# A change to a kernel

A Trainium2 kernel in Tile for eight cores. Each change is traced through the code before it is run; then its result is given, and at the end why.

## The inputs

From the reference program:

~~~python
D_MODEL = 1024
BATCH = 1
SEQ = 256
DEPTH = 1
DEC_BATCH = 1
DEC_SEQ = 1024
PAST_LEN = 128
N_ATT_HEADS = 16
N_KV_GROUPS = 4
ATT_HEAD_DIM = D_MODEL // N_ATT_HEADS
ATT_WIDTH = N_ATT_HEADS * ATT_HEAD_DIM
KV_WIDTH = N_KV_GROUPS * ATT_HEAD_DIM
WINDOW = 128
BLOCK = 128
N_MLSTM_HEADS = 4
MLSTM_WIDTH = D_MODEL
MLSTM_HEAD_DIM = MLSTM_WIDTH // N_MLSTM_HEADS
CHUNK = 128
FORGET_BIAS = 3.0
D_FF = 2816
CONV_WIDTH = 3
EPS = 1e-6
SPLIT_SIZES = (ATT_WIDTH, KV_WIDTH, KV_WIDTH,
               MLSTM_WIDTH, MLSTM_WIDTH, MLSTM_WIDTH, MLSTM_WIDTH,
               2 * N_MLSTM_HEADS, 2 * N_MLSTM_HEADS, 2 * D_MODEL)
IN_WIDTH = int(sum(SPLIT_SIZES))
SPLIT_POINTS = tuple(int(c) for c in np.cumsum(SPLIT_SIZES)[:-1])
kernel_name = "hybrid_bidir_mlstm_swa_encoder"
F32 = jnp.float32
_drawn_inputs = setup_float32
def setup_float32(seed: int = 0) -> dict:
    key = jax.random.key(0)
    ks = jax.random.split(key, 20)
    nrm = lambda k, shape, s: jax.random.normal(k, shape, F32) * s
    gain = lambda k, n: 1.0 + nrm(k, (DEPTH, n), 0.05)
    return {
        "x_prompt": nrm(ks[0], (BATCH, SEQ, D_MODEL), 1.0),
        "x_sample": nrm(ks[1], (DEC_BATCH, DEC_SEQ, D_MODEL), 1.0),
        "pre_mix_norm": gain(ks[2], D_MODEL),
        "w_in": nrm(ks[3], (DEPTH, D_MODEL, IN_WIDTH), D_MODEL ** -0.5),
        "b_in": nrm(ks[4], (DEPTH, IN_WIDTH), 0.02),
        "attn_sink": nrm(ks[5], (DEPTH, N_ATT_HEADS), 0.5),
        "mlstm_norm": gain(ks[6], MLSTM_WIDTH),
        "w_att_branch": nrm(ks[7], (DEPTH, ATT_WIDTH, D_MODEL), ATT_WIDTH ** -0.5),
        "w_mlstm_branch": nrm(ks[8], (DEPTH, MLSTM_WIDTH, D_MODEL), MLSTM_WIDTH ** -0.5),
        "w_out": nrm(ks[9], (DEPTH, D_MODEL, D_MODEL), D_MODEL ** -0.5),
        "post_mix_norm": gain(ks[10], D_MODEL),
        "pre_ffn_norm": gain(ks[11], D_MODEL),
        "w_ffn_up": nrm(ks[12], (DEPTH, D_MODEL, 2 * D_FF), D_MODEL ** -0.5),
        "ffn_conv_w": nrm(ks[13], (DEPTH, CONV_WIDTH, D_FF), CONV_WIDTH ** -0.5),
        "ffn_conv_b": nrm(ks[14], (DEPTH, D_FF), 0.02),
        "w_ffn_down": nrm(ks[15], (DEPTH, D_FF, D_MODEL), D_FF ** -0.5),
        "post_ffn_norm": gain(ks[16], D_MODEL),
    }
def setup_float32(seed=0):
    import zlib
    import numpy as np
    out = dict(_drawn_inputs(seed))
    spreads = {}
    factors = {'attn_sink': 7.523, 'ffn_conv_b': 4.97}
    for name, (base, spread) in spreads.items():
        noise = np.random.default_rng([zlib.crc32(name.encode()), seed]).standard_normal(out[name].shape)
        drawn = base * np.exp(spread * noise) if base else spread * noise
        out[name] = __import__('jax').numpy.asarray(drawn.astype(out[name].dtype))
    for name, factor in factors.items():
        out[name] = (out[name] * factor).astype(out[name].dtype)
    return out
def setup_inputs():
    return {k: jnp.asarray(v).astype(jnp.bfloat16) for k, v in setup_float32(0).items()}
~~~

## The kernel

This version passes the check below. Parts that the changes do not touch are left out, as marked.

~~~python
import numpy as np
import ml_dtypes
import concourse.bass as bass
from concourse import mybir
from concourse.replica_groups import get_cc_xor_peer_info, get_hbm_peer
BF = mybir.dt.bfloat16
F32 = mybir.dt.float32
ACTF = mybir.ActivationFunctionType
ALU = mybir.AluOpType
AX = mybir.AxisListType
EPS = 1e-6
BIG = 1e30
D, FF = 1024, 2816
O_AQ, O_AK, O_AV, O_MQ, O_MK, O_MV, O_MO, O_IF, O_G = 0, 1024, 1280, 1536, 2560, 3584, 4608, 5632, 5648
def input_shard_spec():
    return {}
def _consts():
    p = np.arange(128)
    eye = np.eye(128)
    ij = np.concatenate([eye, eye[:, ::-1]], axis=1).astype(ml_dtypes.bfloat16)
    dist = np.full((128, 4, 128), BIG)
    q, k = p[:, None], p[None, :]
# ... lines 23 to 44 left out
def kernel(tc, ins, outs):
# ... lines 46 to 51 left out
    W = {k: ins[k] for k in ins}
# ... lines 53 to 59 left out
    with ExitStack() as es:
        pool = es.enter_context(tc.sbuf_pool(name="pool", bufs=1))
        wk = es.enter_context(tc.sbuf_pool(name="wk", bufs=2))
        ring1 = es.enter_context(tc.sbuf_pool(name="ring1", bufs=5))
        esP, esA, esM = ExitStack(), ExitStack(), ExitStack()
        ps = esP.enter_context(tc.psum_pool(name="ps", bufs=1))
        pa = esA.enter_context(tc.sbuf_pool(name="pa", bufs=1, reuse_waits="tile"))
        def T(shape, dt=BF, name=None):
            return pool.tile(shape, dt, name=name)
        def TA(shape, dt=BF, name=None):
            return pa.tile(shape, dt, name=name)
        def pmm():
            return ps.tile([128, 512], F32, name="mm", tag="mm", bufs=2)
        def psc():
            return ps.tile([128, 512], F32, name="sc", tag="sc", bufs=2)
        def ptr():
            return ps.tile([128, 1024], BF, name="tr", tag="tr", bufs=2)
        def pacc():
            return ps.tile([128, 512], F32, name="acc", tag="acc", bufs=2)
        def mm(out, pairs):
            n = len(pairs)
            for i, (l, r) in enumerate(pairs):
                nc.tensor.matmul(out, lhsT=l, rhs=r, start=(i == 0), stop=(i == n - 1))
        def wch(ring=None):
            return (ring or ring1).tile([128, 8, 1024], BF, name="wch", tag="wch")
# ... lines 85 to 87 left out
        r_g = T([128, 16], F32, "r_g")
        yrA = T([128, 8, 168], BF, "yrA")
        yrM = T([128, 8, 168], BF, "yrM")
        def wslice(off, mul, n):
            return w_in[:, bass.ds(off + b * mul, n)].rearrange("(k p) c -> p k c", p=128)
        def kp(ap):
            return ap.rearrange("(k p) c -> p k c", p=128)
# ... lines 95 to 142 left out
        S = pid
# ... lines 144 to 178 left out
        def rms_rows(x, np_, col, out, act_sqrt=True):
            junk = wk.tile([128, 1024], BF, name="junk", tag="junk", bufs=1)
            nc.scalar.activation(junk[0:np_, :], x, ACTF.Square, accum_out=ss[0:np_, col:col + 1])
            st = wk.tile([128, 2], F32, name="st", tag="st")
            if act_sqrt:
                nc.scalar.activation(st[0:np_, 0:1], ss[0:np_, col:col + 1], ACTF.Sqrt, scale=1.0 / D, bias=epsc[0:np_, :])
                nc.vector.reciprocal(st[0:np_, 1:2], st[0:np_, 0:1])
            else:
                nc.gpsimd.tensor_scalar(st[0:np_, 0:1], ss[0:np_, col:col + 1], 1.0 / D, EPS, op0=ALU.mult, op1=ALU.add)
                nc.gpsimd.tensor_tensor(st[0:np_, 1:2], st[0:np_, 0:1], half_c[0:np_, :], op=ALU.pow)
            nc.vector.scalar_tensor_tensor(out, x, st[0:np_, 1:2], wbc[0:np_, :], op0=ALU.mult, op1=ALU.mult)
        def warm_pe(n, c=512):
            pd = pmm()
            for _ in range(n):
                nc.tensor.matmul(pd[:, 0:c], lhsT=zer[:, 0:128], rhs=zer[:, 0:c], start=True, stop=True)
        hs, sts = {}, {}
        def t_sq(i):
            x = xt[i]
            st = sts[i] = wk.tile([128, 4], F32, name="st", tag="st")
            junk = wk.tile([128, 1024], BF, name="junk", tag="junk", bufs=1)
            if i == 0:
                nc.scalar.activation(junk[:, 0:512], x[:, 0:512], ACTF.Square, accum_out=st[:, 2:3])
                nc.vector.tensor_tensor_reduce(out=junk[:, 512:1024], in0=x[:, 512:1024], in1=x[:, 512:1024], scale=1.0, scalar=0.0,
                                               op0=ALU.mult, op1=ALU.add, accum_out=st[:, 3:4])
                nc.vector.tensor_tensor(ss[:, 0:1], st[:, 2:3], st[:, 3:4], op=ALU.add)
            else:
                nc.scalar.activation(junk[:], x, ACTF.Square, accum_out=ss[:, i:i + 1])
            nc.scalar.activation(st[:, 0:1], ss[:, i:i + 1], ACTF.Sqrt, scale=1.0 / D, bias=epsc[:])
        def t_xw(i, eng):
            if i in (2, 3):
                hs[i] = (ysM, ysA)[i - 2][:].rearrange("p s c -> p (s c)")[:, 0:1024]
            else:
                hs[i] = wk.tile([128, 1024], BF, name="h", tag="h")[:]
            eng.tensor_tensor(hs[i], xt[i], wbc[:], op=ALU.mult)
        def t_h(i):
            st, h = sts[i], hs[i]
            nc.vector.reciprocal(st[:, 1:2], st[:, 0:1])
            pts = []
            for z in range(2):
                zs = slice(z * 512, z * 512 + 512)
                nc.vector.tensor_scalar(h[:, zs], h[:, zs], st[:, 1:2], None, op0=ALU.mult)
                pt = ptr()
                for k in range(4 * z, 4 * z + 4):
                    nc.tensor.transpose(pt[:, (k % 4) * 128:(k % 4 + 1) * 128], h[:, k * 128:(k + 1) * 128], perm[:])
                pts.append(pt[:, 0:512].rearrange("p (k t) -> p k t", k=4))
            hs[i] = pts
        def t_ev(i):
            nc.scalar.copy(hT[:, 0:4, i * 128:(i + 1) * 128], hs[i][0])
            nc.vector.tensor_copy(hT[:, 4:8, i * 128:(i + 1) * 128], hs[i][1])
        pgv = {}
        def t_mv(i):
            pg = pgv[i] = pmm()
            mm(pg[:, 0:256], [(hT[:, k, i * 128:(i + 1) * 128], wA[:, k, 0:256]) for k in range(8)])
        def t_mve(i):
            nc.vector.tensor_tensor(v[:, i, 0:256], pgv[i][:, 0:256], bbc[:, 0:256], op=ALU.add)
        def t_ai(i):
            pg = pgv[10 + i] = psc()
            mm(pg[:, 0:80], [(hT[:, k, i * 128:(i + 1) * 128], wA[:, k, 256:336]) for k in range(8)])
        def t_aie(i):
            pg = pgv[10 + i]
            nc.vector.tensor_tensor(av[:, i, :], pg[:, 0:64], bbc[:, 256:320], op=ALU.add)
            nc.vector.tensor_tensor(gall[:, i, :], pg[:, 64:80], bbc[:, 320:336], op=ALU.add)
        def proj1(dst, w, c, scale, bc, c0, dve=False):
            pg = pmm()
            mm(pg[:, 0:320], [(w[:, k, c:c + 128], hT[:, k, c0:c0 + 320]) for k in range(8)])
            if dve:
                nc.vector.tensor_scalar(dst[:, c0:c0 + 320], pg[:, 0:320], scale, bcol[:, bc:bc + 1], op0=ALU.mult, op1=ALU.add)
            else:
                nc.scalar.activation(dst[:, c0:c0 + 320], pg[:, 0:320], ACTF.Identity, bias=bcol[:, bc:bc + 1], scale=scale)
# ... lines 248 to 253 left out
        def per_core_cols():
            pt = ptr()
            nc.tensor.transpose(pt[:, 0:9], prow[0:9, :], I_b[0:9, 0:9])
            nc.vector.tensor_scalar(bcol[:, 0:2], pt[:, 0:2], -0.125, None, op0=ALU.mult)
            nc.vector.tensor_copy(bcol[:, 2:4], pt[:, 2:4])
            nc.vector.tensor_scalar(bcol[:, 4:6], pt[:, 4:6], 0.0625, None, op0=ALU.mult)
            nc.vector.tensor_copy(bcol[:, 6:7], pt[:, 6:7])
            nc.vector.tensor_scalar(bcol[:, 7:9], pt[:, 7:9], 16.0, None, op0=ALU.mult)
            nc.gpsimd.tensor_copy(wA[:, :, 400:464], wA[:, :, 336:400])
        def p_ak(c0):
            pg = pmm()
            mm(pg[:, 0:320], [(wA[:, k, 336:464], hT[:, k, c0:c0 + 320]) for k in range(8)])
            for z in range(2):
                zp = slice(z * 64, z * 64 + 64)
                if c0:
                    nc.vector.tensor_scalar(akZ[zp, z, c0:c0 + 320], pg[zp, 0:320], bcol[zp, 6:7], None, op0=ALU.add)
                else:
                    nc.scalar.activation(akZ[zp, z, c0:c0 + 320], pg[zp, 0:320], ACTF.Identity, bias=bcol[zp, 6:7])
        def p_aq(j, c0):
            proj1(aqT[:, j, :], wA, 464 + 128 * j, -0.125, j, c0, c0 > 0)
# ... lines 274 to 290 left out
        def g0():
            for c, e in enumerate((a * 4 + b, (1 - a) * 4 + b, a * 4 + b + 8, (1 - a) * 4 + b + 8)):
                nc.vector.tensor_copy(gsel[:, c, :].unsqueeze(2), gall[:, :, bass.ds(e, 1)])
            nc.vector.tensor_scalar(fx[:, 0, :], gsel[:, 2:4, :].rearrange("p c i -> p (c i)"), 3.0, None, op0=ALU.add)
            nc.scalar.activation(fx[:, 1, :], fx[:, 0, :], ACTF.Abs)
            nc.scalar.activation(fx[:, 2, :], fx[:, 1, :], ACTF.Exp, scale=-1.0)
            nc.scalar.activation(fx[:, 3, :], fx[:, 2, :], ACTF.Ln, bias=1.0)
            nc.vector.scalar_tensor_tensor(lf[:], fx[:, 0, :], 0.0, fx[:, 3, :], op0=ALU.min, op1=ALU.subtract)
            nc.scalar.activation(fx[:, 2, 0:1], fx[:, 3, 0:1], ACTF.Exp)
        E_ = mybir.EngineType
# ... lines 301 to 310 left out
            t_sq(2)
            t_mv(0)
            t_ev(1)
            t_xw(3, nc.vector)
            t_xw(4, nc.gpsimd)
            t_h(2)
            t_mve(0)
            t_sq(3)
            t_mv(1)
            t_ev(2)
            t_h(3)
            t_mve(1)
            t_sq(4)
            t_mv(2)
            t_ai(0)
            t_ev(3)
            t_ai(1)
            t_h(4)
            t_aie(0)
            t_mve(2)
            t_aie(1)
            t_mv(3)
            t_ev(4)
            t_ai(2)
            per_core_cols()
            p_ak(0)
            t_mve(3)
            t_aie(2)
        p_aq(0, 0)
        t_mv(4)
        t_mve(4)
        p_aq(1, 0)
        for i in (3, 4):
            t_ai(i)
            t_aie(i)
        g0()
        p_ak(320)
        nc.gpsimd.memset(ysA[:], 0.0)
        nc.gpsimd.memset(ysM[:], 0.0)
        nsink = T([128, 4], F32, "nsink")
        nc.gpsimd.tensor_scalar(nsink[:], sink16[:], -1.0, None, op0=ALU.mult)
        Dh = TA([128, 4, 512], F32, "Dh")
        for r in range(4):
            nc.gpsimd.tensor_scalar(Dh[:, r, :], dist, tab[:, r:r + 1], None, op0=ALU.mult)
        cf = TA([128, 384], F32, "cf")
        nc.gpsimd.tensor_copy(cf[:, 0:256], cb[:, 512:768])
        nc.gpsimd.tensor_copy(cf[:, 256:384], ij[:, 128:256])
        nc.gpsimd.tensor_copy(I_f32[:], ij[:, 0:128])
        triU, triD, J_f = cf[:, 0:128], cf[:, 128:256], cf[:, 256:384]
        I_f = I_f32[:]
        s_att = TA([128, 640], BF, "s_att")
        s4 = s_att[:, 0:512].rearrange("p (z c) -> p z c", z=2)
        nc.gpsimd.tensor_copy(s4[:, :, 0:128], akZ[:, :, 0:128])
        nc.gpsimd.tensor_copy(s4[:, :, 128:256], akZ[:, :, 512:640])
        nc.gpsimd.tensor_copy(s_att[:, 512:576], av[:, 0, :])
        nc.gpsimd.tensor_copy(s_att[:, 576:640], av[:, 4, :])
        oR = [None, None]
        esC = ExitStack()
        cc = esC.enter_context(tc.collective(
            replica_groups=G8,
            shared_outs=[r_att[:], r_k[:], r_v[:], r_g[:], yrA[:], yrM[:]],
            sems=6))
        def pair_send(sem, sends):
            for arm in tc.SwitchCoreId([mybir.EngineType.Pool], n=128):
                pr = get_hbm_peer(arm.pa)
                to = dict(pid=pr.peer_pid, routing_id=pr.peer_routing_id, dma_engine_mask=pr.peer_dma_mask)
                for dst, src in sends:
                    cc.remote_dma(dst, src, remote_sem=cc.sems[sem], **to)
            cc.wait_inc(cc.sems[sem], 16 * len(sends), acquire=[d for d, _ in sends])
        p_aq(0, 320)
        p_aq(1, 320)
        def chunk(src3, ring=None):
            t = wch(ring)
            nc.sync.dma_start(out=t[:], in_=src3)
            return t
        wg = [chunk(kp(w_in[:, O_G + 1024 * j:O_G + 1024 * (j + 1)])) for j in range(2)]
        gt = T([128, 16, 168], BF, "gt")
        xTo = T([128, 8, 168], BF, "xTo")
        hTo = T([128, 8, 168], BF, "hTo")
        pcol = T([128, 128], F32, "pcol")
        pcb = T([128, 8], BF, "pcb")
        bgh = T([128, 16], F32, "bgh")
        mA = T([128, 8, 168], BF, "mA")
        def f_mo(i):
            pg = pmm()
            mm(pg[:, 0:256], [(hT[:, k, i * 128:(i + 1) * 128], wA[:, k, 720:976]) for k in range(8)] + [(oneb8[:], bbc[:, 336:592])])
            th = wk.tile([128, 256], F32, name="oth", tag="oth")
            nc.scalar.activation(th[:], pg[:, 0:256], ACTF.Tanh, scale=0.5)
            nc.gpsimd.tensor_scalar(og[:, i, :], th[:], 0.5, 0.5, op0=ALU.mult, op1=ALU.add)
        def f_own(h):
            idm = I_b[0:84, 0:84] if h == 0 else J_b[0:84, 44:128]
            hh = wk.tile([128, 1024], BF, name="hh", tag="h")
            rms_rows(xo[h][0:84, :], 84, 5 + h, hh[0:84, :], act_sqrt=False)
            for src, dst in ((xo[h], xTo), (hh, hTo)):
                pt = ptr()
                for k in range(8):
                    nc.tensor.transpose(pt[:, k * 84:(k + 1) * 84], src[0:84, k * 128:(k + 1) * 128], idm)
                nc.vector.tensor_copy(dst[:, :, h * 84:(h + 1) * 84], pt[:, 0:672].rearrange("p (k t) -> p k t", k=8))
            for c in (h * 84, h * 84 + 18):
                nc.gpsimd.tensor_scalar(xTo[:, :, c:c + 1], xTo[:, :, c:c + 1], mL, None, op0=ALU.mult)
        def f_pst():
            pt = ptr()
            nc.tensor.transpose(pt[:, 0:128], pst, I_b)
            nc.vector.tensor_copy(pcol[:], pt[:, 0:128])
            nc.gpsimd.tensor_copy(pcb[:], pcol[:, 24:32])
            nc.gpsimd.tensor_scalar(bgh[:], pcol[:, 0:16], 0.5, None, op0=ALU.mult)
        def f_gate(m):
            pg = pmm()
            w = wg[m // 8]
            mm(pg[:, 0:168], [(w[:, k, (m % 8) * 128:(m % 8 + 1) * 128], hTo[:, k, :]) for k in range(8)])
            th = wk.tile([128, 168], BF, name="gth", tag="gth")
            nc.scalar.activation(th[:], pg[:, 0:168], ACTF.Tanh, scale=0.5, bias=bgh[:, m:m + 1])
            nc.gpsimd.tensor_scalar(gt[:, m, :], th[:], 0.5, 0.5, op0=ALU.mult, op1=ALU.add)
        def ymov(yr, kt, h0, h1):
            bb, j = kt // 2, kt % 2
            return yr[:, 2 * bb + h0:2 * bb + h1, j * 84:(j + 1) * 84]
        def f_wa(m):
            pg = pmm()
            mm(pg[:, 0:168].rearrange("p (a c) -> p a c", a=2), [(wts['wa'][:, k, m * 128:(m + 1) * 128], ymov(yrA, k, 0, 2)) for k in range(8)])
            nc.vector.tensor_tensor(mA[:, m, :], pg[:, 0:168], gt[:, m, :], op=ALU.mult)
        def g1():
            pg = pacc()
            nc.tensor.matmul(pg[:, 0:5], lhsT=triU, rhs=lf[:, 0:5], start=True, stop=True)
            nc.tensor.matmul(pg[:, 5:10], lhsT=triD, rhs=lf[:, 5:10], start=True, stop=True)
            nc.tensor.matmul(pg[:, 16:26], lhsT=ones_f[:], rhs=lf[:], start=True, stop=True)
            nc.vector.tensor_copy(tot[:], pg[:, 16:26])
            nc.vector.memset(pre[:], 0.0)
            for i in (2, 3, 4):
                nc.gpsimd.tensor_tensor(pre[:, i:i + 1], pre[:, i - 1:i], tot[:, i - 1:i], op=ALU.add)
            for i in (3, 2, 1):
                nc.vector.tensor_tensor(pre[:, 5 + i:6 + i], pre[:, 6 + i:7 + i], tot[:, 6 + i:7 + i], op=ALU.add)
            nc.vector.tensor_tensor(Bc[:], pg[:, 0:10], pre[:], op=ALU.add)
            nc.vector.tensor_tensor(u[:], gsel[:, 0:2, :].rearrange("p c i -> p (c i)"), Bc[:], op=ALU.subtract)
        def g2():
            pu = pacc()
            nc.tensor.transpose(pu[0:5, 0:128], u[:, 0:5], I_f)
            nc.tensor.transpose(pu[0:5, 128:256], u[:, 5:10], J_f)
            nc.vector.tensor_copy(ur[0:5, :], pu[0:5, 0:256])
            for d in range(2):
                nc.vector.tensor_tensor_scan(scn[0:5, d * 128:(d + 1) * 128], ur[0:5, d * 128:(d + 1) * 128], ur[0:5, d * 128:(d + 1) * 128],
                                             -BIG, op0=ALU.max, op1=ALU.max)
                nc.vector.tensor_scalar(dg[0:5, d * 5:d * 5 + 5], I_f[0:5, 0:5], scn[0:5, d * 128 + 127:d * 128 + 128], None, op0=ALU.mult)
            nc.vector.tensor_copy(scd[:, ::-1], scn[:, 128:256])
        def g3():
            pb = pacc()
            nc.tensor.matmul(pb[:, 0:10], lhsT=ones_f[:], rhs=dg[:], start=True, stop=True)
            nc.tensor.matmul(pb[:, 10:15], lhsT=scn[:, 0:128], rhs=I_b[:, 0:5], start=True, stop=True)
            nc.tensor.matmul(pb[:, 15:20], lhsT=scd[:], rhs=I_b[:, 0:5], start=True, stop=True)
            nc.vector.tensor_copy(bm[:], pb[:, 0:20])
            nc.vector.memset(cu[:], 0.0)
            nc.vector.memset(sg[:], 0.0)
            for i in (2, 3, 4):
                nc.vector.tensor_tensor(cu[:, i:i + 1], cu[:, i - 1:i], bm[:, i - 1:i], op=ALU.max)
            nc.gpsimd.tensor_copy(sg[:, 0:5], u[:, 0:5])
            nc.gpsimd.tensor_copy(sg[:, 5:6], tot[:, 0:1])
            nc.gpsimd.tensor_tensor(sg[:, 6:7], pre[:, 4:5], tot[:, 4:5], op=ALU.add)
            nc.vector.tensor_tensor(sg[:, 7:8], cu[:, 0:1], bm[:, 0:1], op=ALU.max)
            nc.vector.tensor_tensor(sg[:, 8:9], cu[:, 4:5], bm[:, 4:5], op=ALU.max)
        def f_kx():
            pair_send(1, [(r_k[:], kT[:].rearrange("p j t -> p (j t)")), (r_v[:], v[:].rearrange("p i e -> p (i e)"))])
        def f_gx():
            pair_send(2, [(r_g[:], sg[:])])
        pair_send(0, [(r_att[:], s_att[:])])
        fillers = []
        F = fillers.append
        def fk(j, c0):
            return lambda: proj1(kT[:, j, :], wB, 128 * j, 0.0625, 4 + j, c0, j == 0)
        def fq(j, c0):
            return lambda: proj1(mqT[:, j, :], wB, 256 + 128 * j, 1.0, 2 + j, c0)
        F(fk(0, 0)); F(g1); F(fk(0, 320)); F(fk(1, 0)); F(g2); F(fk(1, 320)); F(f_kx)
        F(fq(0, 0)); F(g3); F(f_gx); F(fq(0, 320)); F(fq(1, 0)); F(fq(1, 320))
        F(f_pst)
        F(lambda: f_own(0))
        F(lambda: f_own(1))
        wts = {}
        F(lambda: wts.update(wa=chunk(kp(W["w_att_branch"][0]))))
        for i in range(5):
            F(lambda i=i: f_mo(i))
        F(lambda: wts.update(wm=chunk(kp(W["w_mlstm_branch"][0])), wo=chunk(kp(W["w_out"][0]))))
        for m in range(16):
            F(lambda m=m: f_gate(m))
        def fill(n):
            for _ in range(n):
                if fillers:
                    fillers.pop(0)()
        pm = esM.enter_context(tc.sbuf_pool(name="pm", bufs=2, reuse_waits="tile"))
        def pm1(shape, dt=BF, name=None):
            return pm.tile(shape, dt, name=name, bufs=1)
        def kb(i0, i1):
            return lambda z: akZ[:, z, i0 * 128:i1 * 128]
        def rk_att(c):
            return lambda z: r_att[:, z * 256 + c:z * 256 + c + 128]
        def avs(i0, i1):
            return [av[:, i, :] for i in range(i0, i1)]
        def segs_of(i):
            if i == 0:
                return [(kb(0, 1), avs(0, 1), 1, 2), (rk_att(0), [r_att[:, 512:576]], 3, 4)]
            if i == 1:
                return [(kb(1, 3), avs(1, 3), 1, 3)]
            if i < 4:
                return [(kb(i - 1, i + 2), avs(i - 1, i + 2), 0, 3)]
            return [(kb(3, 5), avs(3, 5), 0, 2), (rk_att(128), [r_att[:, 576:640]], 3, 4)]
        def to_send(ys, yo, i, scale):
            pt = ptr()
            for j in range(2):
                nc.tensor.transpose(pt[:, j * 128:(j + 1) * 128], yo[:, j * 128:(j + 1) * 128], I_b)
            to_send_evac(ys, pt, i, scale)
        def to_send_evac(ys, pt, i, scale, split=False):
            if split:
                s0 = 2 * (i - 1)
                dst = ys[:, s0:s0 + 2, :].rearrange("p s (j c) -> p j s c", j=2)[:, :, :, 19:83]
                src = pt[:, 0:256].rearrange("p (j s t) -> p j s t", j=2, s=2)
                nc.vector.tensor_tensor(dst, src, scale.unsqueeze(2).unsqueeze(3).to_broadcast([128, 2, 2, 64]), op=ALU.mult)
            for j in range(0 if split else 2):
                if i == 0:
                    dst = ys[:, :, j * 84 + 1:j * 84 + 17]
                    src = pt[:, j * 128:(j + 1) * 128].rearrange("p (s t) -> p s t", s=8)
                else:
                    s0 = 2 * (i - 1)
                    dst = ys[:, s0:s0 + 2, j * 84 + 19:j * 84 + 83]
                    src = pt[:, j * 128:(j + 1) * 128].rearrange("p (s t) -> p s t", s=2)
                if scale is None:
                    nc.vector.tensor_copy(dst, src)
                else:
                    nc.scalar.activation(dst, src, ACTF.Copy, scale=scale[:, j:j + 1])
            y4 = ys[:].rearrange("p s (j c) -> p s j c", j=2)
            if i == 0:
                nc.gpsimd.tensor_copy(y4[:, 1:8, :, 0:1], y4[:, 0:7, :, 16:17])
                nc.gpsimd.tensor_copy(y4[:, 0:7, :, 17:18], y4[:, 1:8, :, 1:2])
            else:
                s0 = 2 * (i - 1)
                e = min(s0 + 2, 7)
                eng = nc.vector if split else nc.gpsimd
                eng.tensor_copy(y4[:, s0 + 1:e + 1, :, 18:19], y4[:, s0:e, :, 82:83])
                f0 = max(s0 - 1, 0)
                eng.tensor_copy(y4[:, f0:s0 + 1, :, 83:84], y4[:, f0 + 1:s0 + 2, :, 19:20])
        blk = {}
        def at_s(p):
            i, rp = order[p // 2], p % 2
            if rp == 0:
                blk[i] = dict(nm=pm.tile([128, 4], F32, name="anm", tag="anm", bufs=3), sm=pm.tile([128, 16], F32, name="asm", tag="asm", bufs=3))
            B = blk[i]
            B[rp] = pm.tile([128, 2, 384], BF, name="P", tag="P", bufs=3)
            for rr in range(2):
                r = 2 * rp + rr
                pS = psc()
                sS = pm.tile([128, 384], F32, name="sS", tag="sS", bufs=3)
                c = 0
                for ks, vl, d0, d1 in segs_of(i):
                    n = len(vl) * 128
                    nc.tensor.matmul(pS[:, c:c + n], lhsT=aqT[:, rp, i * 128:(i + 1) * 128], rhs=ks(rr), start=True, stop=True)
                    c += n
                c = 0
                sg_ = segs_of(i)
                for z, (ks, vl, d0, d1) in enumerate(sg_):
                    n = len(vl) * 128
                    init = nsink[:, r:r + 1] if z == 0 else B["sm"][:, 12 + r:13 + r]
                    acc = B["nm"][:, r:r + 1] if z == len(sg_) - 1 else B["sm"][:, 12 + r:13 + r]
                    nc.vector.tensor_tensor_reduce(out=sS[:, c:c + n], in0=pS[:, c:c + n], in1=Dh[:, r, d0 * 128:d1 * 128],
                                                   scale=1.0, scalar=init, op0=ALU.add, op1=ALU.min, accum_out=acc)
                    c += n
                nc.scalar.activation(B[rp][:, rr, 0:c], sS[:, 0:c], ACTF.Exp, scale=-1.0, bias=B["nm"][:, r:r + 1], accum_out=B["sm"][:, r:r + 1])
            if rp == 1:
                nc.vector.tensor_tensor(B["sm"][:, 4:8], B["nm"][:], nsink[:], op=ALU.subtract)
                nc.scalar.activation(B["sm"][:, 4:8], B["sm"][:, 4:8], ACTF.Exp)
        def at_t(p):
            i, rp = order[p // 2], p % 2
            B = blk[i]
            nb = sum(len(x[1]) for x in segs_of(i))
            pT = ptr()
            for rr in range(2):
                for j in range(nb):
                    nc.tensor.transpose(pT[:, (rr * nb + j) * 128:(rr * nb + j + 1) * 128], B[rp][:, rr, j * 128:(j + 1) * 128], I_b)
            PT = pm.tile([128, 768], BF, name="PT", tag="PT", bufs=3)
            nc.vector.tensor_copy(PT[:, 0:2 * nb * 128], pT[:, 0:2 * nb * 128])
            B[rp] = PT
        def at_v(p):
            i, rp = order[p // 2], p % 2
            B = blk[i]
            vs = [x for s_ in segs_of(i) for x in s_[1]]
            nb = len(vs)
            if rp == 0:
                B["o"] = pacc()
            for rr in range(2):
                r = 2 * rp + rr
                mm(B["o"][:, r * 64:(r + 1) * 64], [(B[rp][:, (rr * nb + j) * 128:(rr * nb + j + 1) * 128], vs[j]) for j in range(nb)])
            if rp == 1:
# ... lines 598 to 600 left out
                yo = pm.tile([128, 256], BF, name="yo", tag="yo")
# ... lines 602 to 605 left out
        def at_step(p):
            if p < 10:
                at_s(p)
            yield
            if 0 <= p - 1 < 10:
                at_t(p - 1)
            yield
            if 0 <= p - 2 < 10:
                at_v(p - 2)
            if p >= 4 and p % 2 == 0:
                i = order[(p - 4) // 2]
                to_send(ysA, blk[i]["yo"], i, None)
# ... lines 618 to 643 left out
        def m_rows():
            for d in range(2):
                src = scn[:, 0:128] if d == 0 else scd[:]
                for i0, i1 in ((0, 1), (1, 5)):
                    pgb = psc()
                    for i in range(i0, i1):
                        nc.tensor.matmul(pgb[:, (i - i0) * 128:(i - i0 + 1) * 128], lhsT=ohb[:, i * 128:(i + 1) * 128], rhs=src, start=True, stop=True)
# ... lines 651 to 658 left out
        def scores(ksrc, n0, n1):
            pS = psc()
            mm(pS[:, 0:n1 - n0], [(ksrc(j), mqT[:, j, n0:n1]) for j in range(2)])
            return pS
# ... lines 663 to 667 left out
        def expw():
            return pm.tile([128, 512], BF, name="ew", tag="ew", bufs=3)
# ... lines 670 to 679 left out
            e = expw()
            nc.scalar.activation(e[:, c:c + 128], Gd[:, 1, jb, :], ACTF.Exp, scale=-1.0, bias=ucol[:, 5 + jb:6 + jb])
            if c > 0:
                nc.scalar.activation(e[:, 0:c], Gb[:, 1, n0:n0 + c], ACTF.Exp, scale=-1.0, bias=ucol[:, 5 + jb:6 + jb])
            nc.vector.tensor_tensor(Adn[:, jb, 0:c + 128], pS[:, 0:c + 128], e[:, 0:c + 128], op=ALU.mult)
        def peer_tile(jb):
            n0, n1 = (0, 128) if jb == 0 else (128, 640)
            pS = scores(lambda j: rk[:, j, jb * 128:(jb + 1) * 128], n0, n1)
            e = expw()
            nc.scalar.activation(e[:, 0:n1 - n0], Gb[:, 1, n0:n1], ACTF.Exp, scale=-1.0, bias=r_g[:, jb:jb + 1])
            nc.vector.tensor_tensor(Apt[:, jb, 0:n1 - n0], pS[:, 0:n1 - n0], e[:, 0:n1 - n0], op=ALU.mult)
        nf = [0]
        fs = {}
        def fin_a(i):
            c = 0 if i == 0 else (i - 1) * 128
            if i == 0:
                up = [(Aup[:, 0, 0:128], v[:, 0, :])]
                dn = [(Adn[:, 0, 0:128], v[:, 0, :]), (Apt[:, 0, 0:128], rv[:, 0, :])]
            else:
                up = [(Aup[:, j, c:c + 128], v[:, j, :]) for j in range(1, i + 1)]
                dn = [(Adn[:, j, c:c + 128], v[:, j, :]) for j in range(i, 5)] + [(Apt[:, j, c:c + 128], rv[:, j, :]) for j in range(1, 5)]
            pal = (pacc, psc, pmm)[nf[0] % 3]
            pU = pal()
            mm(pU[:, 0:257], up)
            pD = pal()
            mm(pD[:, 0:257], dn)
            nf[0] += 1
            fs[i] = dict(pU=pU, pD=pD)
        def fin_d(i, mid=None):
            B = fs[i]
            st = B["st"] = pm.tile([128, 8], F32, name="mst", tag="mst", bufs=5)
            dp = ((0, B["pU"]), (1, B["pD"]))
            for d, p_ in dp:
                nc.vector.scalar_tensor_tensor(st[:, 6 + d:7 + d], p_[:, 256:257], -1.0, flo[:, d * 5 + i:d * 5 + i + 1], op0=ALU.mult, op1=ALU.max)
            if mid:
                mid()
            for d, p_ in dp:
                nc.vector.tensor_tensor(st[:, d:d + 1], p_[:, 256:257], st[:, 6 + d:7 + d], op=ALU.max)
        def fin_r(i):
            B = fs[i]
            st = B["st"]
            nc.vector.reciprocal(st[:, 2:4], st[:, 0:2])
            t1 = B["t1"] = pm.tile([128, 256], F32, name="mt1", tag="mt1", bufs=3)
            nc.scalar.activation(t1[:], B["pU"][:, 0:256], ACTF.Copy, scale=st[:, 2:3])
        def fin_s(i):
            B = fs[i]
            st, t1 = B["st"], B["t1"]
            hb = B["hb"] = pm.tile([128, 256], BF, name="mhb", tag="mhb", bufs=3)
            nc.vector.scalar_tensor_tensor(hb[:], B["pD"][:, 0:256], st[:, 3:4], t1[:], op0=ALU.mult, op1=ALU.add)
            nc.vector.tensor_tensor(hb[:], hb[:], og[:, i, :], op=ALU.mult)
            if i < 4:
                nc.scalar.activation(t1[:], hb[:], ACTF.Square, accum_out=st[:, 5:6])
                nc.gpsimd.tensor_scalar(st[:, 4:5], st[:, 5:6], 256 * EPS, None, op0=ALU.add)
            else:
                nc.vector.tensor_tensor_reduce(out=t1[:], in0=hb[:], in1=hb[:], scale=1.0, scalar=256 * EPS, op0=ALU.mult, op1=ALU.add,
                                               accum_out=st[:, 4:5])
            nc.gpsimd.tensor_tensor(st[:, 6:7], st[:, 4:5], half_c[:], op=ALU.pow)
        def fin_y(i):
            B = fs[i]
            yo = B["yo"] = pm.tile([128, 256], BF, name="yom", tag="yom", bufs=2)
            nc.vector.tensor_scalar(yo[:], B["hb"][:], B["st"][:, 6:7], None, op0=ALU.mult)
        def fin_c(i, split=False):
            pt = ptr()
            for j in range(2):
                nc.tensor.transpose(pt[:, j * 128:(j + 1) * 128], fs[i]["yo"][:, j * 128:(j + 1) * 128], I_b)
            to_send_evac(ysM, pt, i, mnorm, split)
        def wa_mm(m, pg):
            o = pg[:, (m % 3) * 168:(m % 3 + 1) * 168].rearrange("p (a c) -> p a c", a=2)
            mm(o, [(wts['wa'][:, k, m * 128:(m + 1) * 128], ymov(yrA, k, 0, 2)) for k in range(8)])
        def wa_ev(m0, pg, n):
            nc.vector.tensor_tensor(mA[:, m0:m0 + n, :], pg[:, 0:n * 168].rearrange("p (m c) -> p m c", m=n), gt[:, m0:m0 + n, :], op=ALU.mult)
        def fix(yr, halves=(0, 1)):
            y5 = yr[:].rearrange("p (b a) (j c) -> p b a j c", a=2, j=2)
            for a0 in halves:
                for d, s in ((17, 16), (83, 82)):
                    dst = y5[:, :, a0, :, d:d + 1].squeeze(3)
                    src = y5[:, :, 1 - a0, :, s:s + 1].squeeze(3)
                    nc.vector.scalar_tensor_tensor(dst, src, m7, dst, op0=ALU.mult, op1=ALU.add)
        m_carry()
        mt = []
        rows = m_rows()
        for _ in range(4):
            mt.append(lambda: next(rows, None))
        for jb in range(5):
            mt.append(lambda jb=jb: own_tile(jb))
            mt.append(lambda jb=jb: peer_tile(jb))
        for p in range(6, 14):
            for z, _ in enumerate(at_step(p)):
                if z < 2:
                    fill(1)
                if mt:
                    mt.pop(0)()
        incA = cc.remote_dma_broadcast_einops(yrA[:], ysA[:], remote_sem=cc.sems[3], rearrange="R p S f -> S p R f")
        cc.wait_inc(cc.sems[3], incA, acquire=[yrA[:]])
        while mt:
            mt.pop(0)()
            mt and mt.pop(0)()
            fill(1)
        while fillers:
            fill(1)
        up_w = W["w_ffn_up"][0]
        wu = [None] * 6
        def up_chunk(c, ring):
            n = 512 if c < 5 else 256
            t = wch(ring)
            if c:
                gate_src = yrA if c == 1 else yrM
                nc.gpsimd.tensor_copy(t[0:1, 0, 0:1], gate_src[0:1, 0, 0:1])
                nc.gpsimd.tensor_copy(t[0:1, 0, 512:513], gate_src[0:1, 0, 0:1])
            nc.sync.dma_start(out=t[:, :, 0:n], in_=kp(up_w[:, c * 512:c * 512 + n]))
            nc.sync.dma_start(out=t[:, :, 512:512 + n], in_=kp(up_w[:, FF + c * 512:FF + c * 512 + n]))
            wu[c] = t
        up_chunk(0, ring1)
        with tc.manual_schedule(engines={E_.PE, E_.DVE, E_.Activation, E_.Pool, E_.SP}):
            for i in range(3):
                fin_a(i)
            fin_d(0)
            fin_r(0)
            fin_d(1)
            fin_r(1)
            fin_s(0)
            fin_a(3)
            fin_d(2)
            fin_r(2)
            up_chunk(1, ring1)
            fin_s(1)
            fin_a(4)
            fin_d(3, lambda: fin_y(0))
            fin_r(3)
            fix(yrA)
            fin_s(2)
            fin_c(0)
            wa0, wa1, wa2 = pmm(), pmm(), pacc()
            wa_mm(0, wa0)
            wa_mm(1, wa0)
            fin_d(4, lambda: fin_y(1))
            fin_r(4)
            fin_s(3)
            fin_c(1)
            wa_mm(2, wa0)
            fin_y(2)
            fin_s(4)
            fin_c(2)
            wa_mm(3, wa1)
            fin_y(3)
            fin_c(3, True)
            wa_mm(4, wa1)
            fin_y(4)
            fin_c(4, True)
            wa_mm(5, wa1)
            wa_mm(6, wa2)
            wa_mm(7, wa2)
            incM = cc.remote_dma_broadcast_einops(yrM[:], ysM[:], remote_sem=cc.sems[4], rearrange="R p S f -> S p R f")
            cc.wait_inc(cc.sems[4], incM, acquire=[yrM[:]])
            wa_ev(0, wa0, 3)
            wa_ev(3, wa1, 3)
            wa_ev(6, wa2, 2)
        esC.close()
        esM.close()
        esA.close()
        esP.close()
        ps = es.enter_context(tc.psum_pool(name="psb", bufs=1))
        pbp = es.enter_context(tc.sbuf_pool(name="pbp", bufs=1, reuse_waits="tile"))
        wkb = es.enter_context(tc.sbuf_pool(name="wkb", bufs=2, reuse_waits="tile"))
        ring2 = es.enter_context(tc.sbuf_pool(name="ring2", bufs=3, reuse_waits="tile"))
        def TB(shape, dt=BF, name=None):
            return pbp.tile(shape, dt, name=name)
        def pb_():
            return ps.tile([128, 512], F32, name="b", tag="b", bufs=6)
        def ptb():
            return ps.tile([128, 1024], BF, name="tb", tag="b", bufs=6)
        def pacc2():
            return ps.tile([128, 512], F32, name="ac2", tag="ac2", bufs=2)
        bgc, wpm, wpf, wpo = pcol[:, 0:16], pcol[:, 16:24], pcol[:, 24:32], pcol[:, 32:40]
        cw = [pcol[:, 40 + 22 * t:62 + 22 * t] for t in range(3)]
        cbv = pcol[:, 106:128]
        wd = [None] * 3
        def dn_chunk(c, ring):
            n = 8 if c < 2 else 6
            t = wch(ring)
            nc.sync.dma_start(out=t[:, 0:n, :], in_=kp(W["w_ffn_down"][0, c * 1024:c * 1024 + n * 128, :]))
            wd[c] = t
        up_chunk(2, ring2)
        up_chunk(3, ring2)
        up_chunk(4, ring2)
        up_chunk(5, ring1)
        mg = TB([128, 8, 168], BF, "mg")
        x1 = TB([128, 8, 168], BF, "x1")
        h2 = TB([128, 8, 168], BF, "h2")
        xw = TB([128, 8, 168], BF, "xw")
        rs2 = TB([128, 168], F32, "rs2")
        wpfB = TB([128, 8, 84], BF, "wpfB")
        nc.gpsimd.tensor_copy(wpfB[:], pcb[:].unsqueeze(2).to_broadcast([128, 8, 84]))
        def bc(col, n, w):
            return col.unsqueeze(2).to_broadcast([128, n, w])
        def merge(h, q):
            c0 = h * 84
            pg = pb_()
            p3 = pg[:, 0:336].rearrange("p (m t) -> p m t", m=4)
            for m4 in range(4):
                m = q * 4 + m4
                mm(p3[:, m4, :], [(wts['wm'][:, k, m * 128:(m + 1) * 128], ymov(yrM, k, h, h + 1).squeeze(1)) for k in range(8)])
            t = wkb.tile([128, 4, 84], BF, name="mgt", tag="mgt")
            nc.vector.tensor_tensor(t[:], p3, gt[:, 8 + q * 4:12 + q * 4, c0:c0 + 84], op=ALU.mult)
            nc.vector.tensor_tensor(mg[:, q * 4:q * 4 + 4, c0:c0 + 84], t[:], mA[:, q * 4:q * 4 + 4, c0:c0 + 84], op=ALU.add)
        def warm(func, src=None):
            d = wkb.tile([1, 1], F32, name="warm", tag="warm")
            nc.scalar.activation(d[:], epsc[0:1, :] if src is None else src, func, scale=1.0 if src is None else 0.0)
        def wo_mm(h, q, pg, m4s):
            for m4 in m4s:
                m = q * 4 + m4
                mm(pg[:, m4 * 84:(m4 + 1) * 84], [(wts['wo'][:, k, m * 128:(m + 1) * 128], mg[:, k, h * 84:h * 84 + 84]) for k in range(8)])
        class MixNorm:
            def __init__(self, h):
                self.h = h
                self.c = slice(h * 84, h * 84 + 84)
                self.sq = wkb.tile([128, 8, 84], BF, name="sqa", tag="sq", bufs=3)
                self.ow = wkb.tile([128, 8, 84], BF, name="ow", tag="ow")
            def evac(self, q, pg):
                sl = slice(q * 4, q * 4 + 4)
                p3 = pg[:, 0:336].rearrange("p (m t) -> p m t", m=4)
                nc.scalar.activation(self.sq[:, sl, :], p3, ACTF.Square)
                nc.vector.tensor_tensor(self.ow[:, sl, :], p3, bc(wpm[:, sl], 4, 84), op=ALU.mult)
            def ss(self, sq):
                pn = pacc2()
                mm(pn[:, 0:84], [(onesb[:], sq[:, m, :]) for m in range(8)])
                s_ = wkb.tile([128, 84], F32, name="rs", tag="rs")
                nc.scalar.activation(s_[:], pn[:, 0:84], ACTF.Sqrt, scale=1.0 / D, bias=epsc[:])
                return s_
            def ss1(self):
                self.s1 = self.ss(self.sq)
            def norm1(self):
                ow, c = self.ow, self.c
                rs = wkb.tile([128, 84], F32, name="rr", tag="rr")
                nc.vector.reciprocal(rs[:], self.s1[:])
                self.sq2 = wkb.tile([128, 8, 84], BF, name="sqb", tag="sq", bufs=3)
                qs = [slice(q * 4, q * 4 + 4) for q in range(2)]
                for sl in qs:
                    nc.vector.tensor_tensor(ow[:, sl, :], ow[:, sl, :], rs[:].unsqueeze(1).to_broadcast([128, 4, 84]), op=ALU.mult)
                for sl in qs:
                    nc.vector.tensor_tensor(x1[:, sl, c], ow[:, sl, :], xTo[:, sl, c], op=ALU.add)
                for sl in qs:
                    nc.vector.tensor_tensor(xw[:, sl, c], x1[:, sl, c], wpfB[:, sl, :], op=ALU.mult)
            def sqr2(self, q):
                sl = slice(q * 4, q * 4 + 4)
                nc.scalar.activation(self.sq2[:, sl, :], x1[:, sl, self.c], ACTF.Square)
            def ss2(self):
                self.s2 = self.ss(self.sq2)
            def norm2(self):
                nc.vector.reciprocal(rs2[:, self.c], self.s2[:])
            def h2(self):
                nc.gpsimd.tensor_tensor(h2[:, :, self.c], xw[:, :, self.c], rs2[:, self.c].unsqueeze(1).to_broadcast([128, 8, 84]), op=ALU.mult)
        dn_chunk(0, ring1)
        dn_chunk(1, ring1)
        f = TB([128, 22, 2, 82], BF, "f")
        NU = 5
        def up_mm(i, pg, h0, h1):
            src = xw if i < NU else h2
            w = wu[i // 4]
            ca = (i % 4) * 128
            mm(pg[:, h0 * 84:h1 * 84], [(w[:, k, ca:ca + 128], src[:, k, h0 * 84:h1 * 84]) for k in range(8)])
            s4 = src[:].rearrange("p k (a c) -> p k a c", a=2)
            o = pg[:, 168 + h0 * 82:168 + h1 * 82].rearrange("p (a c) -> p a c", c=82)
            mm(o, [(w[:, k, 512 + ca:512 + ca + 128], s4[:, k, h0:h1, 1:83]) for k in range(8)])
        def up_a(i):
            U = ups[i]
            if i < NU:
                asb = wkb.tile([128, 168], F32, name="asb", tag="asb", bufs=3)
                nc.vector.tensor_tensor(asb[:], U["pg"][:, 0:168], rs2[:], op=ALU.mult)
                base = asb[:]
            else:
                base = U["pg"][:, 0:168]
            U["sh"] = lambda off0, off1: bass.AP(tensor=base.tensor, offset=base.offset + off0, ap=[base.ap[0], [84 + off1 - off0, 2], [1, 82]])
            cv = U["cv"] = wkb.tile([128, 2, 82], F32, name="cv", tag="cv", bufs=3)
            nc.scalar.activation(cv[:], U["sh"](1, 1), ACTF.Copy, scale=cw[1][:, i:i + 1])
        def up_b1(i):
            U = ups[i]
            cv = U["cv"]
            nc.vector.scalar_tensor_tensor(cv[:], U["sh"](0, 2), cw[0][:, i:i + 1], cv[:], op0=ALU.mult, op1=ALU.add)
        def up_b2(i):
            U = ups[i]
            cv = U["cv"]
            nc.vector.scalar_tensor_tensor(cv[:], U["sh"](2, 0), cw[2][:, i:i + 1], cv[:], op0=ALU.mult, op1=ALU.add)
            ge = U["ge"] = wkb.tile([128, 2, 82], F32, name="ge", tag="ge", bufs=3)
            nc.scalar.activation(ge[:], cv[:], ACTF.Gelu_apprx_tanh, bias=cbv[:, i:i + 1])
        def up_c(i):
            U = ups[i]
            ge = U["ge"]
            dst = ge[:] if i < NU else f[:, i, :, :]
            nc.vector.tensor_tensor(dst, ge[:], U["pg"][:, 168:332].rearrange("p (a c) -> p a c", a=2), op=ALU.mult)
            if i < NU:
                nc.gpsimd.tensor_tensor(f[:, i, :, :], ge[:], rs2[:].rearrange("p (a c) -> p a c", a=2)[:, :, 1:83], op=ALU.mult)
        g = []
        x1T = [TB([82, 1024], BF, f"x1T{h}") for h in range(2)]
        def res_rows(h):
            if h == 0:
                src = x1[:, :, 1:83]
            else:
                xr = wkb.tile([128, 8, 84], BF, name="xr", tag="ow")
                nc.gpsimd.tensor_copy(xr[:, :, 81::-1], x1[:, :, 85:167])
                src = xr[:, :, 0:82]
            pt = ptb()
            for m in range(8):
                nc.tensor.transpose(pt[0:82, m * 128:(m + 1) * 128], src[:, m, :], I_b)
            nc.scalar.copy(x1T[h][:], pt[0:82, :])
        n0, n1_ = MixNorm(0), MixNorm(1)
        ups = [dict() for _ in range(22)]
        with tc.manual_schedule(engines={E_.PE, E_.DVE, E_.Activation}):
            warm(ACTF.Sqrt)
            fix(yrM, (0,))
            merge(0, 0)
            fix(yrM, (1,))
            merge(0, 1)
            merge(1, 0)
# ... lines 994 to 1031 left out
            for i in range(24):
# ... lines 1033 to 1043 left out
                if i == NU:
                    dn_chunk(2, ring1)
                if i in (8, 10):
                    res_rows((i - 8) // 2)
                if i == 12 or i == 16:
                    g.append(wch(ring2))
                    nc.gpsimd.memset(g[-1][0:82], 0.0)
# ... lines 1051 to 1053 left out
        def down_alloc(nb):
            return [pb_() for _ in range(nb)]
        def dmm(po, h, m, k0, k1):
            per = 8 // len(po)
            for k in range(k0, k1):
                nc.tensor.matmul(po[m // per][:, (m % per) * 82:(m % per + 1) * 82], lhsT=wd[k // 8][:, k % 8, m * 128:(m + 1) * 128],
                                 rhs=f[:, k, h, :], start=(k == 0), stop=(k == 21))
        def fin_evac(h, po, q, sq, ow):
            per = 8 // len(po)
            sl = slice(q * per, q * per + per)
            p3 = po[q][:, 0:per * 82].rearrange("p (m t) -> p m t", m=per)
            dst = (lambda t_: t_[:, sl, 0:82]) if h == 0 else (lambda t_: t_[:, sl, 81::-1])
            nc.scalar.activation(dst(sq), p3, ACTF.Square)
            nc.vector.tensor_tensor(dst(ow), p3, bc(wpo[:, sl], per, 82), op=ALU.mult)
# ... lines 1068 to 1080 left out
        def store_piece(h, c0, c1, eng):
            base = 0 if h == 0 else 128
            def ov(ap, p):
                v_ = ap.rearrange("(s p) d -> p s d", p=p)
                return v_ if h == 0 else v_[:, ::-1, :]
            so = ov(outs[1][0, base * 4:base * 4 + 512, :], 64)
            po_ = ov(outs[0][0, base:base + 128, :], 16)
            s0, p0 = (18, 0) if h == 0 else (0, 66)
            nc.sync.dma_start(out=so[:, :, c0:c1], in_=g[h][s0:s0 + 64, :, c0:c1])
            eng.dma_start(out=po_[:, :, c0:c1], in_=g[h][p0:p0 + 16, :, c0:c1])
        def fin_tail(h, sq, ow):
# ... lines 1092 to 1098 left out
            st = wkb.tile([128, 2], F32, name="fst", tag="fst")
# ... lines 1100 to 1104 left out
            tmp = wkb.tile([128, 8, 84], BF, name="ftmp", tag="sq", bufs=3)
# ... lines 1106 to 1108 left out
            P = [(0, 512, 2 * h), (512, 1024, 2 * h + 1)]
# ... lines 1110 to 1114 left out
        sqf = [wkb.tile([128, 8, 84], BF, name="sqf", tag="sq", bufs=3) for _ in range(2)]
        owf = [wkb.tile([128, 8, 84], BF, name="owf", tag="ow") for _ in range(2)]
# ... lines 1117 to 1134 left out
~~~

## The check

Each version is built for the chip and then run in the instruction-level simulator with its race detector on. The run must end, and the outputs must be finite and agree with the reference within bounds. A version can fail by a data race, a semaphore race, a deadlock, NaN or inf, wrong values, a read of memory that it has not written, or a refusal by the build. The simulator fills memory that was never written with NaN and refuses most reads of bytes that still belong to an earlier tile. Tile gives a tile its slot at its first write; tiles of one tag take their slots in the order in which the code first writes them, while other ready work may be reordered; a deadlock over slots is found when the kernel is built. The race detector takes semaphore waits and drains, with what follows from them, as order. Queue order serves between TensorE's matmuls and transposes, except in the row-tile case below; on another engine it does not order a compute instruction's write after an earlier compute instruction's read, whatever the distance. It also counts as data races, when nothing orders them, two engines on one PSUM bank and 32-partition quadrant, reads included; two matmuls from different row tiles of one tiling mode into one bank and quadrant; and two Pool instructions in which different Q7 cores both read or both write the same 16 partitions, the cores being counted from each operand's start partition. A wait on an engine's compute instruction covers its earlier compute instructions. Most reads of SBUF or PSUM bytes last written under another tensor's name are refused, padding included.

## Change 1, to the kernel above

~~~diff
--- before.py
+++ after.py
@@ -414,8 +414,8 @@
             nc.vector.tensor_copy(pcol[:], pt[:, 0:128])
             nc.gpsimd.tensor_copy(pcb[:], pcol[:, 24:32])
             nc.gpsimd.tensor_scalar(bgh[:], pcol[:, 0:16], 0.5, None, op0=ALU.mult)
-        def f_gate(m):
-            pg = pmm()
+        def f_gate(m, pg=None):
+            pg = pg or pmm()
             w = wg[m // 8]
             mm(pg[:, 0:168], [(w[:, k, (m % 8) * 128:(m % 8 + 1) * 128], hTo[:, k, :]) for k in range(8)])
             th = wk.tile([128, 168], BF, name="gth", tag="gth")
@@ -487,7 +487,7 @@
         for i in range(5):
             F(lambda i=i: f_mo(i))
         F(lambda: wts.update(wm=chunk(kp(W["w_mlstm_branch"][0])), wo=chunk(kp(W["w_out"][0]))))
-        for m in range(16):
+        for m in range(12):
             F(lambda m=m: f_gate(m))
         def fill(n):
             for _ in range(n):
@@ -783,7 +783,7 @@
             n = 512 if c < 5 else 256
             t = wch(ring)
             if c:
-                gate_src = yrA if c == 1 else yrM
+                gate_src = yrM
                 nc.gpsimd.tensor_copy(t[0:1, 0, 0:1], gate_src[0:1, 0, 0:1])
                 nc.gpsimd.tensor_copy(t[0:1, 0, 512:513], gate_src[0:1, 0, 0:1])
             nc.sync.dma_start(out=t[:, :, 0:n], in_=kp(up_w[:, c * 512:c * 512 + n]))
@@ -801,7 +801,6 @@
             fin_a(3)
             fin_d(2)
             fin_r(2)
-            up_chunk(1, ring1)
             fin_s(1)
             fin_a(4)
             fin_d(3, lambda: fin_y(0))
@@ -810,6 +809,7 @@
             fin_s(2)
             fin_c(0)
             wa0, wa1, wa2 = pmm(), pmm(), pacc()
+            f_gate(12, ps.tile([128, 512], F32, name="trf", tag="tr", bufs=2))
             wa_mm(0, wa0)
             wa_mm(1, wa0)
             fin_d(4, lambda: fin_y(1))
@@ -822,13 +822,16 @@
             fin_c(2)
             wa_mm(3, wa1)
             fin_y(3)
+            f_gate(13, psc())
             fin_c(3, True)
             wa_mm(4, wa1)
             fin_y(4)
+            wa_mm(5, wa1)
             fin_c(4, True)
-            wa_mm(5, wa1)
             wa_mm(6, wa2)
+            f_gate(14, psc())
             wa_mm(7, wa2)
+            f_gate(15, psc())
             incM = cc.remote_dma_broadcast_einops(yrM[:], ysM[:], remote_sem=cc.sems[4], rearrange="R p S f -> S p R f")
             cc.wait_inc(cc.sems[4], incM, acquire=[yrM[:]])
             wa_ev(0, wa0, 3)
@@ -859,6 +862,7 @@
             t = wch(ring)
             nc.sync.dma_start(out=t[:, 0:n, :], in_=kp(W["w_ffn_down"][0, c * 1024:c * 1024 + n * 128, :]))
             wd[c] = t
+        up_chunk(1, ring1)
         up_chunk(2, ring2)
         up_chunk(3, ring2)
         up_chunk(4, ring2)
~~~

### Trace

1. The diff, hunk by hunk.
 - `def f_gate(m, pg=None)` with `pg = pg or pmm()`: an optional PSUM tile; otherwise tag `mm`.
 - `range(12)`: four fillers leave the list; gates 12 to 15 move.
 - `gate_src = yrM`: chunk 1 now reads `yrM` instead of `yrA` on Pool.
 - `up_chunk(1, ring1)` leaves the manual block and reappears before `up_chunk(2, ring2)`.
 - `f_gate(12, ps.tile(... F32, name="trf", tag="tr", bufs=2))`: a float32 tile in tag `tr`.
 - `f_gate(13..15, psc())`: tag `sc`; tags `gth` and buffers `gt`, `hTo`, `wg[1]`, `bgh` are touched.
 - `wa_mm(5, wa1)` moves ahead of `fin_c(4, True)`.

2. Does every gate still get computed once? Fillers compute m = 0, 1, ..., 11; the block computes 12, 13, 14, 15. Each writes `gt[:, m, :]`, columns 0:168. `wa_ev(0, wa0, 3)`, `wa_ev(3, wa1, 3)` and `wa_ev(6, wa2, 2)` read gt 0 to 7, all from fillers drained by `while fillers: fill(1)`. `merge(h, q)` reads `gt[:, 8 + q * 4:12 + q * 4, ...]`: q=0 reads 8 to 11, q=1 reads 12 to 15. Merge is in the later manual block, and Tile tracks gt from Pool to DVE. All 16 are written before they are read.

3. Are the moved gates' inputs ready? `hTo` comes from `f_own(0)` and `f_own(1)`, `bgh` from `f_pst`; all are fillers preceding the gates. `w = wg[m // 8]` gives `wg[1]` for 12 to 15, with columns (m % 8) * 128 = 512, 640, 768, 896 up to 1024. Within the chunk's 1024 columns.

4. Does `wg[1]` still own its slot then? Tag `wch` in ring1 has 5 slots, by the printed code first written in this order: wg0, wg1, wa, wm, wo. Next is chunk 0, taking wg0's slot, whose last readers are gates 0 to 7 in the fillers. Then comes chunk 1, needing a free slot; wg1's is now read until gate 15. Had `up_chunk(1)` stayed after `fin_r(2)`, Pool's first copy into it would stand before gate 12 in manual order and wait for a slot that only later reads free, a cycle. The diff removes that line and places it after the block, where gate 15 is behind it in program order. This closes.

5. Does the rest of ring1 still proceed? After chunk 1 come chunk 5, `dn_chunk(0)` (slot of wm, last read by merge), `dn_chunk(1)` (slot of wo, last read by `wo_mm`) and `dn_chunk(2)`; chunks 1 and 5 have the slots of wa (last read by `wa_mm(7)`) and wg1. SP issues the ring2 chunks and chunk 5 ahead of the dn chunks, and none of the earlier ones waits on merge. `wu[1]` is set before `up_mm(4)` to `up_mm(7)` use `wu[i // 4]`. No circular wait arises.

6. Is the new `yrM` read ordered and written? `cc.wait_inc(cc.sems[4], incM, acquire=[yrM[:]])` stands before chunk 1's Pool copies in the code, and those read `yrM[0:1, 0, 0:1]`. The acquire makes the received bytes a tracked write. The copies write elements 0 and 512 of partition 0 of `t`, then both DMAs overwrite columns 0:512 and 512:1024; Tile orders those writes. `fix(yrM, ...)` on DVE writes columns 17 and 83 within each 84, not column 0, and Tile tracks the tile in any case. The copies' source and destination both start at partition 0, so Q7 core 0 handles both.

7. PSUM tag `sc`, two banks. `fin_a(1)` takes both (nf = 1 selects `psc`). `fin_a(4)` (nf = 4, again `psc`) takes both after `fin_s(1)`. Gate 13 is next. pU of 4 is last read by Activation in `fin_r(4)`, pD of 4 by DVE in `fin_s(4)`. The order is fin_d(4), fin_r(4), fin_s(3), fin_c(1), wa_mm(2), fin_y(2), fin_s(4), fin_c(2), wa_mm(3), fin_y(3), then gate 13. Both reads precede it. Gate 14 takes the other bank; gate 15 returns to gate 13's bank, whose Tanh precedes it in order. No wait points forward.

8. PSUM tag `tr`, two banks. fin_c(0) takes one, `trf` the other, fin_c(1) returns to the first after Activation's evacuation of fin_c(0), fin_c(2) returns to `trf`'s after gate 12's Tanh. All those readers stand earlier. Is the size right? 512 float32 are 2048 bytes, as are 1024 bf16: one bank, with no growth of the tag.

9. Tags `mm` and `acc`: wa0 and wa1 hold both mm banks until `wa_ev`. A gate falling through to `pmm()` here would wait on `wa_ev`, later in program order. Could `pg or pmm()` fall through? Each of the four calls passes a tile, and the right side runs only if that tile is falsy. The printed lines show no falsy tile, though the tile's truth value is not printed. `wa2` takes an acc bank of `fin_a(3)`, released by fin_r(3) and fin_s(3), before its first write at `wa_mm(6)`.

10. Could has_written bits be harmed? Gates 12 to 15 use banks apart from wa0, wa1 and wa2. The Trainium skill's PSUM page says the first matmul of a group clears bits over its bank only, over the quadrants it writes, and later ones add. Each gate's group of 8 has start at k=0 and runs unbroken on TensorE. In wa1, groups 3, 4, 5 use disjoint columns 0:168, 168:336, 336:504 in sequence; moving group 5 before fin_c(4) interleaves nothing within a group.

11. Are reads of shared PSUM slots complete under the right name? Gate reads `pg[:, 0:168]`, exactly what its matmul wrote. `fin_c` reads `pt[:, 0:256]`, written by two transposes of 128 columns. No stale padding is read.

12. Do the added engine operations obey memory rules? Tanh on Activation reads PSUM float32 and writes `th` in SBUF; Pool's tensor_scalar reads and writes SBUF only. Pool never sees PSUM, as the skill's PSUM page requires.

13. Tag `gth`, two buffers: gate 12 reuses gate 10's, 13 reuses 11's, 14 waits for Pool's read in gate 12, 15 for gate 13. The Pool reads stand earlier in the manual order. On Pool, gate 12's scaling sits before fin_s(3)'s additions, and gate 15's before the broadcast. Gate 15 depends on PE and Activation work that waits for no later Pool instruction. The broadcast's wait on other cores follows gates every core executes, so no core withholds its send.

14. Does removing chunk 1 from the block lose a needed wait? Its copies from `yrA` only delayed the DMA; `fix(yrA)` and `wa_mm` depend on `yrA` through `acquire=[yrA[:]]`, still present. The parts left out include `m_carry`, `m_rows` and `own_tile`; the list keeps its earlier filler order, and `if fillers` guards an empty list.

15. Weighing: no fault found. The riskiest new access is gate 15's use of `wg[1]`, which holds one of the slots of chunk 1's tag; the relocated `up_chunk(1, ring1)` after the manual block closes it. Residual doubt lies in the truth test of a tile and unseen lines. The forecast is a pass.

Verdict before the run: it passes the check (chance of passing: 88 in 100).

### Result

The version passed the check.

## Why change 1 passed

A near version deadlocked:

~~~text
concourse.bass_interp.DeadlockException: Deadlock detected!
Tile wch_2031 (needed by I-2032, InstTensorCopy from kernel.py::787) is waiting for a slot of tag 'wch' (without tag= or offset=, a tile's tag is its name) of pool 'ring1' (bufs=5); all of that tag's slots are held by wch_1518, wch_1724, wch_1726, wch_1958, wch_548.
If the tiles on a line above must be live at the same time, raise bufs= for their tag or give some of them another tag.
Core 0, ins I-2033, InstTensorCopy from kernel.py::788 deadlocked waiting for instruction I-2032, InstTensorCopy from kernel.py::787 to start in instruction I-2033
[cut]
~~~

From that version to this one:

~~~diff
--- before.py
+++ after.py
@@ -784,5 +784,5 @@
             t = wch(ring)
             if c:
-                gate_src = yrA if c == 1 else yrM
+                gate_src = yrM
                 nc.gpsimd.tensor_copy(t[0:1, 0, 0:1], gate_src[0:1, 0, 0:1])
                 nc.gpsimd.tensor_copy(t[0:1, 0, 512:513], gate_src[0:1, 0, 0:1])
@@ -802,5 +802,4 @@
             fin_d(2)
             fin_r(2)
-            up_chunk(1, ring1)
             fin_s(1)
             fin_a(4)
@@ -864,4 +863,5 @@
             nc.sync.dma_start(out=t[:, 0:n, :], in_=kp(W["w_ffn_down"][0, c * 1024:c * 1024 + n * 128, :]))
             wd[c] = t
+        up_chunk(1, ring1)
         up_chunk(2, ring2)
         up_chunk(3, ring2)
~~~

The easiest break was `wg[1]`'s `ring1` slot. Tag `wch` has `bufs=5`; by the printed code it is first written as wg0, wg1, wa, wm, wo, then chunk 0, then chunk 1. Chunk 0 takes wg0's slot, since gates 0 to 7 are all fillers. Chunk 1 needs another slot, and gates 12 to 15 now read `wg[1]` inside the manual block.

In the near version `up_chunk(1, ring1)` stood after `fin_r(2)`, ahead of those gates. Its first copy (I-2032) needed wch_2031, while wch_548, wch_1518, wch_1724, wch_1726 and wch_1958 held all five slots; likely these are wg1, wa, wm, wo and chunk 0. Pool, held in order by `tc.manual_schedule`, could not pass that copy to reach `fin_s(1)`'s `half_c[:]` power. So `fin_y(1)`, `fin_c(1)` and PE's later gate 13 stalled, and gate 15's read that frees wg1 never came. That chain is traced from the code; the printed part of the message gives only the waiting copies, the slot and its holders.

Here the call stands after the block, so gate 15's matmuls precede it. The deciding rules are the task's first-write slot rule and the code's manual order.

On a chip. No chip run of this version is shown, and a pass in the simulator leaves that open.

The trace in hindsight. Step 4 decided it: it foresaw the near version's deadlock and named the relocated call as the cure.

Step 9 is false in one part: "A gate falling through to `pmm()` here would wait on `wa_ev`". Gate 12 stands before `wa_mm(0)`, when neither wa0 nor wa1 has been written, so it would not; gates 13 to 15 follow `wa_mm(3)`, so the claim holds for them.

Step 13's "The broadcast's wait on other cores" is also wrong: `cc.wait_inc` executes nothing here; later accesses to `yrM` wait.

The pass settles step 9's doubt on a tile's truth through gate 13: falling through there would hold PE before `fin_c(3, True)`'s transposes, which DVE must evacuate before it reaches `wa_ev(0, wa0, 3)`, a deadlock by the code. Gates 14 and 15 stand after the last transposes, so the same wait closes no such cycle for them. The conclusions of steps 2 to 14 otherwise stand, with left-out lines unproved.

To carry over. When readers of a ring buffer are moved into a manually ordered block, list the holders of every slot and check that no allocation needing their slot is issued earlier in that block. If one is, follow each engine's order from the allocation to the read that frees the slot.
